# A change to a kernel

A Trainium2 kernel in raw Bass. Each change is traced through the code before it is run; then its result is given, and at the end why.

## The inputs

From the reference program:

~~~python
D_MODEL = 1024
BATCH = 1
SEQ = 1024
DEPTH = 1
DEC_BATCH = 8
DEC_SEQ = 8
PAST_LEN = 8192
PAGE_SIZE = 128
MIX_WIDTH = D_MODEL
WIDTH_A = MIX_WIDTH // 2
WIDTH_B = MIX_WIDTH - WIDTH_A
CHUNK = 128
HEADS_A = 8
HEAD_DIM_A = WIDTH_A // HEADS_A
POOL_WINDOWS = (2, 4, 8, 16)
POOL_GROUPS = len(POOL_WINDOWS)
POOL_GROUP_DIM = WIDTH_B // POOL_GROUPS
POOL_HIST = max(POOL_WINDOWS) - 1
PROJ_WIDTH = 2 * WIDTH_A + WIDTH_B
N_MEM = 256
X_HEADS = 4
X_HEAD_DIM = D_MODEL // X_HEADS
N_EXPERT_GROUPS = 4
EXPERTS_PER_GROUP = 4
N_EXPERTS = N_EXPERT_GROUPS * EXPERTS_PER_GROUP
TOP_K_INNER = 2
D_EXPERT = D_MODEL // 4
EPS = 1e-6
kernel_name = "hymba_gmlp_pool_hmoe_step"
~~~

The reference program's inputs, by name, type and shape:

~~~text
x_prompt: float32 [1, 1024, 1024]
x_sample: float32 [8, 8, 1024]
cache_mem_k: float32 [1, 8, 256, 4, 256]
cache_mem_v: float32 [1, 8, 256, 4, 256]
state_pool: float32 [1, 8, 15, 512]
mem_prompt: float32 [1, 256, 1024]
g_mix: float32 [1, 1024]
w_in: float32 [1, 1024, 1536]
g_v: float32 [1, 512]
w_s: float32 [1, 8, 128, 128]
b_s: float32 [1, 8, 128]
w_pool: float32 [1, 4, 128, 128]
s_pool: float32 [1, 512]
w_out: float32 [1, 1024, 1024]
g_mem: float32 [1024]
g_xattn: float32 [1, 1024]
w_xq: float32 [1, 1024, 1024]
w_xk: float32 [1, 1024, 1024]
w_xv: float32 [1, 1024, 1024]
w_xo: float32 [1, 1024, 1024]
g_ffn: float32 [1, 1024]
w_group: float32 [1, 1024, 4]
b_group: float32 [1, 4]
w_router: float32 [1, 1024, 16]
b_router: float32 [1, 16]
w_gate: float32 [1, 16, 1024, 256]
w_up: float32 [1, 16, 1024, 256]
w_down: float32 [1, 16, 256, 1024]
g_final: float32 [1024]
~~~

## The kernel

This version passes the check below. Parts that the changes do not touch are left out, as marked.

~~~python
from contextlib import ExitStack
import numpy as np
import concourse.bass as bass
from concourse import mybir
F32 = mybir.dt.float32
I32 = mybir.dt.int32
BF16 = mybir.dt.bfloat16
F32R = mybir.dt.float32r
ALU = mybir.AluOpType
ACT = mybir.ActivationFunctionType
AX_X = mybir.AxisListType.X
ds = bass.ds
P = 128
D = 1024
KC = D // P
SEQ = 1024
NB, NL = 8, 8
ROWS_S = NB * NL
NT = SEQ // P + 1
TS = NT - 1
WA = 512
HA, DHA = 8, 64
WINDOWS = (2, 4, 8, 16)
NG = len(WINDOWS)
HIST = max(WINDOWS) - 1
NM = 256
MC = NM // P
XH, XD = 4, 256
DC = XD // P
EG, EE = 4, 4
NE = EG * EE
# ... lines 32 to 34 left out
PAIRS = 2 * (SEQ + ROWS_S)
# ... lines 36 to 38 left out
NL2 = EG + NE
def banded():
    main = np.zeros((3, P, NG, P), np.float32)
    prev = np.zeros((2, P, NG, P), np.float32)
# ... lines 43 to 61 left out
class Sems:
    def __init__(self, nc, ctx, tag):
        self.nc, self.ctx, self.tag = nc, ctx, tag
    def __call__(self, name, n=None):
        if n is None:
            return self.ctx.enter_context(self.nc.semaphore(f"{self.tag}_{name}"))
        return [self(f"{name}{i}") for i in range(n)]
# ... lines 69 to 76 left out
def bcast(ap, n):
    return ap.rearrange("p (a o) -> p a o", o=1).to_broadcast([ap.shape[0], ap.shape[1], n])
def memory_block(nc, io, keep):
    with ExitStack() as ctx:
        sem = Sems(nc, keep["all"], "m")
        sb = lambda n, s, d=F32: ctx.enter_context(nc.sbuf_tensor("m_" + n, s, d))
        wv = sb("wv", [P, KC, D])
        wk = keep["wkq"]
        xin = sb("xin", [P, MC, D])
        xs = sb("xs", [P, MC, D])
        hT = sb("hT", [P, MC, KC, P])
        knat = sb("knat", [P, MC, D])
        junk = sb("junk", [P, D], BF16)
        st = sb("st", [P, 4 * MC])
        ps, ident, nhalf = keep["ps"], keep["ident"], keep["nhalf"]
        x_ld, wk_ld, wv_ld, c_ld, win_ld = sem("x_ld", MC), sem("wk_ld"), sem("wv_ld"), sem("c_ld"), keep["win_ld"]
        id_ok, sq_ok, r_ok, xs_ok = sem("id_ok"), sem("sq_ok"), sem("r_ok"), sem("xs_ok")
        tr_ok, hT_ok, k_ps, v_ps, kn_ok, vn_ok = (sem(n) for n in ("tr_ok", "hT_ok", "k_ps", "v_ps", "kn_ok", "vn_ok"))
        kT_ps, kT_ok, out_st = sem("kT_ps"), sem("kT_ok"), sem("out_st")
        block = ctx.enter_context(nc.Block())
        @block.sync
        def _(sp):
            for m in range(MC):
                sp.dma_start(xin[:, m, :], io["mem"][m * P:(m + 1) * P, :]).then_inc(x_ld[m], 16)
            sp.dma_start(keep["gcol"][:, :], io["gcol"]).then_inc(c_ld, 16)
# ... lines 102 to 107 stand in the diff
            for m in range(MC):
                sp.wait_ge(vn_ok, 2 * (m + 1))
                sp.dma_start(io["mem_v"][m * P:(m + 1) * P, :], keep["V"][:, m, :]).then_inc(out_st, 16)
            sp.wait_ge(out_st, 16 * 2 * MC)
        @block.gpsimd
        def _(pool):
            pool.memset(ident[:, :], 0.0).then_inc(id_ok, 1)
            pool.memset(nhalf[:, :], -0.5).then_inc(id_ok, 1)
            pool.wait_ge(id_ok, 2)
            pool.affine_select(out=ident[:, :], in_=ident[:, :], compare_op=ALU.not_equal, fill=1.0, base=0,
                               pattern=[[-1, P]], channel_multiplier=1).then_inc(id_ok, 1)
            for m in range(MC):
                pool.wait_ge(sq_ok, m + 1)
                pool.tensor_scalar(st[:, 4 * m + 1:4 * m + 2], st[:, 4 * m:4 * m + 1], 1.0 / D, EPS, ALU.mult,
# ... lines 122 to 126 left out
        def _(act):
            for m in range(MC):
                act.wait_ge(x_ld[m], 16)
                if m:
                    act.wait_ge(sq_ok, m)
                act.activation(junk[:, :], xin[:, m, :], ACT.Square, accum_out=st[:, 4 * m:4 * m + 1]).then_inc(sq_ok, 1)
            for m in range(MC):
                for h in range(2):
                    act.wait_ge(k_ps, 2 * m + h + 1)
                    act.copy(knat[:, m, h * 512:(h + 1) * 512], ps[:, 2 + 2 * m + h, :]).then_inc(kn_ok, 1)
            for m in range(MC):
                for h in range(2):
                    act.wait_ge(v_ps, 2 * m + h + 1)
                    bank = (6, 7, 2, 3)[2 * m + h]
                    act.copy(keep["V"][:, m, h * 512:(h + 1) * 512], ps[:, bank, :]).then_inc(vn_ok, 1)
        @block.vector
        def _(dve):
            dve.wait_ge(c_ld, 16)
            for m in range(MC):
                dve.wait_ge(r_ok, 2 * m + 2)
                dve.tensor_scalar(xs[:, m, :], xin[:, m, :], st[:, 4 * m + 2:4 * m + 3], None, ALU.mult).then_inc(xs_ok, 1)
            for m in range(MC):
                dve.wait_ge(tr_ok, m + 1)
                dve.tensor_tensor(hT[:, m, :, :], ps[:, 0:2, :].rearrange("p b (c t) -> p (b c) t", t=P),
# ... lines 151 to 156 left out
        def _(pe):
            pe.wait_ge(id_ok, 3)
            for m in range(MC):
# ... lines 160 to 162 left out
                for c in range(KC):
                    last = pe.transpose(ps[:, c // 4, c % 4 * P:(c % 4 + 1) * P], xs[:, m, c * P:(c + 1) * P], ident[:, :])
                last.then_inc(tr_ok, 1)
            def project(w, banks, done):
                for m in range(MC):
                    pe.wait_ge(hT_ok, m + 1)
                    for h in range(2):
                        for c in range(KC):
                            last = pe.matmul(ps[:, banks[2 * m + h], :], hT[:, m, c, :], w[:, c, h * 512:(h + 1) * 512],
                                             start=(c == 0), stop=(c == KC - 1))
                        last.then_inc(done, 1)
            pe.wait_ge(wk_ld, 16)
            project(wk, (2, 3, 4, 5), k_ps)
            pe.wait_ge(wv_ld, 16)
            pe.wait_ge(kn_ok, 2)
            project(wv, (6, 7, 2, 3), v_ps)
            pe.wait_ge(kn_ok, 4)
            for m in range(MC):
                if m:
                    pe.wait_ge(kT_ok, m)
                for c in range(KC):
# ... lines 184 to 205 stand in the diff
        z = [sb(f"z{i}", [P, WA]) for i in range(2)]
        u, vg, vn, a, poolT = (sb(n, [P, WA]) for n in ("u", "vg", "vn", "a", "poolT"))
        catT = sb("catT", [P, KC, P])
        junk, junkv = sb("junk", [P, D], BF16), sb("junkv", [P, WA], BF16)
# ... lines 210 to 226 stand in the diff
            def load_x(t, like):
                if like >= 2:
                    sp.wait_ge(xs_ok, t - 1)
                sp.dma_start(xin[:, like % 2, :], io["x"][ds(t * P, P), :]).then_inc(x_ld[like % 2], 16)
            def load_xr(t, like):
# ... lines 232 to 241 stand in the diff
            sp.dma_start(io["pool_s"][:, 0:HIST - NL, :], io["state"][:, NL:HIST, :]).then_inc(state_st, 16)
            def step(s, like):
                if like + 2 < NT:
                    load_x(s + 2, like + 2)
                if like >= 1:
                    sp.wait_ge(x1_ok, 2 * s)
                    sp.dma_start(x1_dram[ds((s - 1) * P, P), :], xr[:, (like - 1) % 2, :]).then_inc(x1_st[(like - 1) % 2], 16)
                if like + 1 < NT:
                    load_xr(s + 1, like + 1)
            steps(sp, step, NT + 1, 2, 6)
            sp.wait_ge(x1_st[0], 16 * 5)
            sp.wait_ge(x1_st[1], 16 * 4)
            sp.wait_ge(out_st, 16 * 4)
# ... lines 255 to 261 stand in the diff
                               pattern=[[0, HA], [1, ROWS_S]], channel_multiplier=-1).then_inc(mask_ok, 1)
            def x_rms(t, like):
                c = 4 * (like % 2)
                pool.wait_ge(sq_ok, t + 1)
                pool.tensor_scalar(st[:, c + 1:c + 2], st[:, c:c + 1], 1.0 / D, EPS, ALU.mult, ALU.add).then_inc(mean_ok, 1)
                pool.wait_ge(mean_ok, t + 1)
                if like >= 2:
                    pool.wait_ge(xs_ok, t - 1)
                pool.tensor_tensor(st[:, c + 2:c + 3], st[:, c + 1:c + 2], nhalf[:, :], ALU.pow).then_inc(r_ok, 1)
            x_rms(0, 0)
            x_rms(1, 1)
            def step(s, like):
                if like + 2 < NT:
                    x_rms(s + 2, like + 2)
                if like < NT:
                    pool.wait_ge(vsq_ok, s + 1)
                    pool.tensor_scalar(st[:, 9:10], st[:, 8:9], 1.0 / WA, EPS, ALU.mult, ALU.add).then_inc(vmean_ok, 1)
# ... lines 279 to 287 left out
                if like == TS:
                    pool.wait_ge(vn_ok, s + 1)
                    pool.dma_start(io["chunk_v_s"], vn[0:ROWS_S, :]).then_inc(out_st, 16)
                    pool.wait_ge(z_ok, s + 1)
                    pool.dma_start(io["pool_s"][:, HIST - NL:HIST, :], z[TS % 2][0:ROWS_S, :]).then_inc(out_st, 16)
# ... lines 293 to 295 left out
        def _(act):
            def square(t, like):
                act.wait_ge(x_ld[like % 2], 8 * (t - like % 2) + 16)
# ... lines 299 to 302 left out
                act.activation(junk[:, :], xin[:, like % 2, :], ACT.Square,
# ... lines 304 to 306 left out
            def step(s, like):
                if like >= 1:
# ... lines 309 to 311 left out
                    act.copy(poolT[:, :], ps[:, 6, :]).then_inc(poolT_ok, 1)
# ... lines 313 to 323 left out
                if like >= 1:
# ... lines 325 to 327 left out
                    act.copy(catT[:, 0:KC // 2, :], ps[:, 5, :].rearrange("p (c t) -> p c t", t=P)).then_inc(aT_ok, 1)
# ... lines 329 to 335 left out
        def _(dve):
            def scale(t, like):
# ... lines 338 to 340 left out
                dve.tensor_scalar(xs[:, like % 2, :], xin[:, like % 2, :], st[:, 4 * (like % 2) + 2:4 * (like % 2) + 3], None,
                                  ALU.mult).then_inc(xs_ok, 1)
            def read_hT(t, like):
# ... lines 344 to 346 left out
                dve.tensor_tensor(hT[like % 2][:, :, :], ps[:, 0:2, :].rearrange("p b (c t) -> p (b c) t", t=P),
# ... lines 348 to 351 left out
            def step(s, like):
# ... lines 353 to 368 left out
                if like < NT:
# ... lines 370 to 374 left out
                    dve.scalar_tensor_tensor(out=vn[:, :], in0=vg[:, :], scalar=st[:, 10:11], in1=gv[:, :],
                                             op0=ALU.mult, op1=ALU.mult).then_inc(vn_ok, 1)
                    dve.wait_ge(z_ps, s + 1)
                    if like >= 2:
                        dve.wait_ge(pool_ps, s)
                    dve.tensor_copy(z[like % 2][:, :], ps[:, 4, :]).then_inc(z_ok, 1)
                if like >= 1:
                    if like == 1:
                        dve.wait_ge(xr_ld[0], 16)
                    else:
                        par = (like - 1) % 2
                        dve.wait_ge(xr_ld[par], 8 * (s - 1 - par) + 16)
                    for h in range(2):
# ... lines 388 to 394 stand in the diff
            def turn(t, like):
                pe.wait_ge(xs_ok, t + 1)
                if like >= 1:
                    pe.wait_ge(hT_ok, t)
                for c in range(KC):
                    last = pe.transpose(ps[:, c // 4, c % 4 * P:(c % 4 + 1) * P], xs[:, like % 2, c * P:(c + 1) * P],
                                        ident[:, :])
                last.then_inc(tr_ps, 1)
            def project(s, like, bank, col, done):
                for c in range(KC):
                    last = pe.matmul(ps[:, bank, :], hT[like % 2][:, c, :], w_in[:, c, col:col + WA],
                                     start=(c == 0), stop=(c == KC - 1))
                last.then_inc(done, 1)
            def mix(t, like):
# ... lines 409 to 412 left out
                before = None if like == 0 else hist if like == TS else z[(like - 1) % 2]
                for g in range(NG):
                    cols = slice(g * P, (g + 1) * P)
                    last = pe.matmul(ps[:, 6, cols], z[like % 2][:, cols], band[:, var, g, :], start=True,
                                     stop=before is None)
                    if before is not None:
                        last = pe.matmul(ps[:, 6, cols], before[:, cols], bandp[:, 0 if like < TS else 1, g, :],
# ... lines 420 to 424 left out
                rows = P if like < TS else ROWS_S
                wt, b0 = (wsT, 0) if like < TS else (wsTs, P)
                pe.matmul(ps[0:rows, 5, :], bias[:, b0:b0 + rows], head_of[:, :], start=True, stop=False,
                          skip_group_check=True)
                for h in range(HA):
                    last = pe.matmul(ps[0:rows, 5, h * DHA:(h + 1) * DHA], wt[0:rows, h, 0:rows],
                                     vn[0:rows, h * DHA:(h + 1) * DHA], start=False, stop=(h == HA - 1),
                                     skip_group_check=True)
                last.then_inc(mix_ps, 1)
            def turn_mixed(t, like):
                pe.wait_ge(poolT_ok, t + 1)
                for g in range(NG):
                    last = pe.matmul(ps[:, 6, g * P:(g + 1) * P], w_pool[:, g, :], poolT[:, g * P:(g + 1) * P],
                                     start=True, stop=True)
                last.then_inc(y_ps, 1)
                pe.wait_ge(a_ok, t + 1)
                for c in range(WA // P):
                    last = pe.transpose(ps[:, 5, c * P:(c + 1) * P], a[:, c * P:(c + 1) * P], ident[:, :])
                last.then_inc(aT_ps, 1)
            def out(t, like):
                pe.wait_ge(aT_ok, t + 1)
                pe.wait_ge(y_ok, t + 1)
                for h in range(2):
                    if h == 0 and like >= 1:
                        pe.wait_ge(x1_ok, 2 * t)
                    for c in range(KC):
                        last = pe.matmul(ps[:, 7 if h == 0 else 5, :], catT[:, c, :], w_out[:, c, h * 512:(h + 1) * 512],
# ... lines 452 to 458 stand in the diff
                if like >= 1:
                    mix(s - 1, like - 1)
                if like + 1 < NT:
                    turn(s + 1, like + 1)
                if like < NT:
                    pe.wait_ge(hT_ok, s + 1)
                    if like >= 1:
                        pe.wait_ge(vg_ok, s)
                    project(s, like, 3, WA, v_ps)
                if like >= 1:
                    turn_mixed(s - 1, like - 1)
                if like < NT:
                    if like >= 1:
                        pe.wait_ge(z_ok, s)
                    project(s, like, 4, 2 * WA, z_ps)
# ... lines 474 to 476 left out
                if like >= 1:
                    if like == 1:
                        pe.wait_ge(wout_ld, 16)
# ... lines 480 to 511 left out
        bank = None
# ... lines 513 to 516 left out
def attention_block(nc, io, keep, x1_dram, y_dram):
    plan = attention_plan()
    PAIR = 2 * P
    SCALE = float(XD) ** -0.5
    with ExitStack() as ctx:
        sem = Sems(nc, keep["all"], "t")
        sb = lambda n, s, d=F32: ctx.enter_context(nc.sbuf_tensor("t_" + n, s, d))
        w_q, KT, V, X, ps, ident, nhalf = (keep[n] for n in ("wkq", "KT", "V", "x", "ps", "ident", "nhalf"))
        w_o = sb("w_o", [P, KC, D])
        hT, qT, pT, oT = (sb(n, [P, KC, PAIR]) for n in ("hT", "qT", "pT", "oT"))
# ... lines 527 to 530 left out
        qS, oS = sb("qS", [P, KC, ROWS_S]), sb("oS", [P, KC, ROWS_S])
# ... lines 532 to 535 left out
        NRING = 3
        xS_ld, x_ld, wo_ld, kv_ld, fill_st = sem("xS_ld"), sem("x_ld"), sem("wo_ld"), sem("kv_ld", NRING), sem("fill_st")
        sq_ok, r_ok, xs_ok = (sem(n) for n in ("sq_ok", "r_ok", "xs_ok"))
        done = {k: sem(k + "_ps") for k in ("th", "qs", "qst", "kv", "tps", "tp", "oT", "q", "sc", "ts", "out", "outs")}
        t_ok, rot_ok = sem("t_ok"), sem("rot_ok", 2)
        qS_ok, qT_ok, pT_ok, oT_ok, hT_ok, kv_ok, pS_ok = (
            sem(n) for n in ("qS_ok", "qT_ok", "pT_ok", "oT_ok", "hT_ok", "kv_ok", "pS_ok"))
        max_ok, nb_ok, exp_ok, inv_ok, p_ok = (sem(n) for n in ("max_ok", "nb_ok", "exp_ok", "inv_ok", "p_ok"))
# ... lines 544 to 556 left out
        block = ctx.enter_context(nc.Block())
        @block.sync
        def _(sp):
            def load_kv(i):
                if i >= NRING:
                    sp.wait_ge(done["kv"], i - NRING + 1)
                src = io["kc"][i] if i < NB else io["vc"][i - NB]
                sp.dma_start(ring[:, i % NRING, :], src).then_inc(kv_ld[i % NRING], 16)
            sp.dma_start(X[:, TS, :], x1_dram[TS * P:NT * P, :]).then_inc(xS_ld, 16)
            for t in range(TS):
                sp.dma_start(X[:, t, :], x1_dram[t * P:(t + 1) * P, :]).then_inc(x_ld, 16)
# ... lines 568 to 586 left out
        def _(act):
            def square(n):
                act.wait_ge(xS_ld if n == 0 else x_ld, 16 if n == 0 else 16 * TS)
# ... lines 590 to 593 left out
            def exps(k, cols, out, groups):
                act.wait_ge(nb_ok, k + 1)
                for g in range(groups):
                    last = act.activation(out[:, g * NM:(g + 1) * NM], cols[:, g * NM:(g + 1) * NM], ACT.Exp,
                                          bias=sm[:, 1, 4 * (k % 4) + g:4 * (k % 4) + g + 1], scale=SCALE,
# ... lines 599 to 602 left out
            for op, n, rot in plan:
# ... lines 604 to 607 left out
                elif kind == "qs":
                    act.wait_ge(done["qs"], n)
                    act.copy(E[0:ROWS_S, 0, op[1] * 512:(op[1] + 1) * 512], bank[0:ROWS_S, :]).then_inc(rot_ok[rot % 2], 1)
                elif kind == "qst":
                    act.wait_ge(done["qst"], 1)
                    act.copy(qS[:, :, :], bank.rearrange("p (c t) -> p c t", t=ROWS_S)).then_inc(rot_ok[rot % 2], 1)
                elif kind == "q":
# ... lines 615 to 617 left out
                    act.copy(qT[:, 2 * op[2]:2 * op[2] + 2, :], bank.rearrange("p (c t) -> p c t", t=PAIR)).then_inc(
                        rot_ok[rot % 2], 1)
                elif kind == "kv":
                    act.wait_ge(done["kv"], n)
                    if op[1] < NB:
                        b = op[1]
                        act.copy(sS[:, :, b * 32:(b + 1) * 32], bank[:, 0:64].rearrange("p (m r) -> p m r", m=MC)).then_inc(
                            rot_ok[rot % 2], 1)
                    else:
                        b = op[1] - NB
                        act.copy(oS[:, :, b * NL:(b + 1) * NL], bank[:, 0:64].rearrange("p (c r) -> p c r", r=NL)).then_inc(
# ... lines 629 to 637 left out
                elif kind == "tps":
                    act.wait_ge(done["tps"], 1)
                    act.copy(pS[:, :, :], bank.rearrange("p (m r) -> p m r", m=MC)).then_inc(rot_ok[rot % 2], 1)
        @block.vector
        def _(dve):
# ... lines 643 to 658 left out
            for op, n, rot in plan:
                kind = op[0]
                bank = None if rot is None else ps[:, 2 + rot % 2, :]
                if kind == "th":
# ... lines 663 to 669 left out
                    dve.tensor_tensor(hT[:, :, j * P:(j + 1) * P], ps[:, 0:2, :].rearrange("p b (c t) -> p (b c) t", t=P),
# ... lines 671 to 692 left out
                elif kind == "outs":
                    dve.wait_ge(done["outs"], n)
                    x = X[0:ROWS_S, TS, op[1] * 512:(op[1] + 1) * 512]
                    dve.tensor_tensor(x, x, bank[0:ROWS_S, :], ALU.add).then_inc(rot_ok[rot % 2], 1)
# ... lines 697 to 704 left out
        def _(pe):
            for op, n, rot in plan:
# ... lines 707 to 713 left out
                if kind == "th":
                    pe.wait_ge(xs_ok, op[1] + 1)
                    for c in range(KC):
                        last = pe.transpose(ps[:, c // 4, c % 4 * P:(c % 4 + 1) * P], xs[:, c * P:(c + 1) * P], ident[:, :])
                elif kind == "tp":
                    pe.wait_ge(p_ok, 2 * op[1] + op[2] + 1)
                    for c in range(KC):
                        last = pe.transpose(ps[:, c // 4, c % 4 * P:(c % 4 + 1) * P], E[:, op[2], c * P:(c + 1) * P],
                                            ident[:, :])
                elif kind == "qs":
                    pe.wait_ge(keep["wkq_ld"], 16)
                    pe.wait_ge(t_ok, TPOS[("th", 0)] + 1)
                    for k in range(KC):
                        last = pe.matmul(bank[0:ROWS_S, :], hT[:, k, 0:ROWS_S], w_q[:, k, op[1] * 512:(op[1] + 1) * 512],
                                         start=(k == 0), stop=(k == KC - 1))
                elif kind == "qst":
                    read_out(pe, lambda o: o[0] == "qs")
                    for c in range(KC):
                        last = pe.transpose(bank[:, c * ROWS_S:(c + 1) * ROWS_S], E[0:ROWS_S, 0, c * P:(c + 1) * P],
                                            ident[0:ROWS_S, 0:ROWS_S])
                elif kind == "q":
                    pe.wait_ge(t_ok, TPOS[("th", 2 * op[1] + 2)] + 1)
                    for i in range(2):
                        c = 2 * op[2] + i
                        for k in range(KC):
                            last = pe.matmul(bank[:, i * PAIR:(i + 1) * PAIR], w_q[:, k, c * P:(c + 1) * P], hT[:, k, :],
# ... lines 740 to 789 left out
                elif kind == "ts":
                    read_out(pe, lambda o: o[0] == "kv" and o[1] < NB)
                    for mc in range(MC):
                        for rg in range(2):
                            last = pe.transpose(bank[:, rg * NM + mc * P:rg * NM + (mc + 1) * P],
                                                sS[:, mc, rg * P:(rg + 1) * P], ident[:, :])
                elif kind == "tps":
                    read_out(pe, lambda o: o[0] == "ts")
                    for mc in range(MC):
                        for rg in range(2):
                            last = pe.transpose(bank[:, mc * NM + rg * P:mc * NM + (rg + 1) * P],
                                                ES[:, rg, mc * P:(mc + 1) * P], ident[:, :])
                elif kind == "outs":
                    if op[1] == 0:
                        read_out(pe, lambda o: o[0] == "kv" and o[1] >= NB)
                    for c in range(KC):
                        last = pe.matmul(bank[0:ROWS_S, :], oS[:, c, :], w_o[:, c, op[1] * 512:(op[1] + 1) * 512],
                                         start=(c == 0), stop=(c == KC - 1))
                last.then_inc(done[kind], 1)
def routing_block(nc, io, keep, h_dram):
    with ExitStack() as ctx:
        sem = Sems(nc, keep["all"], "r")
        sb = lambda n, s, d=F32: ctx.enter_context(nc.sbuf_tensor("r_" + n, s, d))
        X, ps, ident, nhalf = keep["x"], keep["ps"], keep["ident"], keep["nhalf"]
        POS, WT, IDX, TAB = (keep[n] for n in ("pos", "wt", "idx", "tab"))
# ... lines 815 to 819 left out
        wr = sb("wr", [P, KC, NL2])
        brow = sb("brow", [1, NL2])
        ones = sb("ones", [P, P])
        before = sb("before", [P, P])
# ... lines 824 to 826 left out
        hT = [sb(f"hT{i}", [P, KC, P]) for i in range(2)]
# ... lines 828 to 837 left out
        run = sb("run", [P, NT + 1, NE])
        rank = sb("rank", [P, NT, NE])
        big = sb("big", [P, K2, P])
        cmp9 = sb("cmp9", [P, NE, NTHR])
        tl, ea, eb, base = (sb(n, [P, NE]) for n in ("tl", "ea", "eb", "base"))
        rk, bk, fl, rr, tt, pf = (sb(n, [P, K2]) for n in ("rk", "bk", "fl", "rr", "tt", "pf"))
        cmp8 = sb("cmp8", [P, K2, NTHR - 1])
        A = sb("A", [P, K2, NTILE])
        te = sb("te", [P, NTILE, NE])
        tef = sb("tef", [P, NTILE])
        first, started, used = sb("first", [P, NTILE]), sb("started", [P, NTILE]), sb("used", [P, NE])
        tt32 = sb("tt32", [P, NTILE, NTILE])
        ones_ok, c_ld, h_st = sem("ones_ok"), sem("c_ld"), sem("h_st", XB)
        sq_ok, r_ok, xs_ok, tr_ps, hT_ok, lg_ps, lg_ok = (
# ... lines 852 to 858 stand in the diff
        fall4 = cst[:, 0:4]
        thr = cst[:, 4:4 + NTHR]
        itile = cst[:, 4 + NTHR:4 + NTHR + NTILE]
        irow = cst[:, 4 + NTHR + NTILE:]
        block = ctx.enter_context(nc.Block())
        @block.sync
        def _(sp):
            for dst, src in consts:
                sp.dma_start(dst, src).then_inc(c_ld, 16)
            for n in range(NT):
                sp.wait_ge(xs_ok, n + 1)
                sp.dma_start(h_dram[n * P:(n + 1) * P, :], xs[:, n % XB, :]).then_inc(h_st[n % XB], 16)
            for b in range(XB):
                sp.wait_ge(h_st[b], 16 * len(range(b, NT, XB)))
            sp.wait_ge(tab_ok, 1)
# ... lines 874 to 877 left out
        @block.gpsimd
        def _(pool):
            pool.memset(ones[:, :], 1.0).then_inc(ones_ok, 1)
            for n in range(NT):
                pool.wait_ge(sq_ok, n + 1)
                pool.tensor_scalar(st[:, 4 * n + 1:4 * n + 2], st[:, 4 * n:4 * n + 1], 1.0 / D, EPS, ALU.mult,
                                   ALU.add).then_inc(r_ok, 1)
                pool.wait_ge(r_ok, 2 * n + 1)
                pool.tensor_tensor(st[:, 4 * n + 2:4 * n + 3], st[:, 4 * n + 1:4 * n + 2], nhalf[:, :],
                                   ALU.pow).then_inc(r_ok, 1)
        @block.scalar
        def _(act):
            def square(n):
# ... lines 891 to 896 stand in the diff
                if n + AHEAD < NT:
                    square(n + AHEAD)
                act.wait_ge(tr_ps, n + 1)
# ... lines 900 to 905 stand in the diff
            act.activation(m["ex"][:, :], m["dm"][:, :], ACT.Exp).then_inc(ex_ok, 1)
        @block.tensor
# ... lines 908 to 917 stand in the diff
                pe.wait_ge(xs_ok, n + 1)
                if n >= 2:
                    pe.wait_ge(hT_ok, n - 1)
                for c in range(KC):
                    last = pe.transpose(ps[:, BT(n).start + c // 4, c % 4 * P:(c % 4 + 1) * P], xs[:, n % XB, c * P:(c + 1) * P],
                                        ident[:, :])
# ... lines 924 to 930 stand in the diff
            pe.matmul(ps[:, 4, 0:NT * NE], ones[:, :], Mf, start=True, stop=True).then_inc(cnt_ps, 1)
            pe.wait_ge(AB_ok, 1)
            for i in range(K2):
                last = pe.matmul(ps[:, 5, 0:NTILE], big[:, i, :], A[:, i, :], start=(i == 0), stop=(i == K2 - 1))
            last.then_inc(idx_ps, 1)
        @block.vector
        def _(dve):
            dve.wait_ge(c_ld, 16 * len(consts))
            for n in range(NT):
                dve.wait_ge(r_ok, 2 * n + 2)
                if n >= XB:
                    dve.wait_ge(tr_ps, n - XB + 1)
                    dve.wait_ge(h_st[n % XB], 16 * (n // XB))
                dve.scalar_tensor_tensor(out=xs[:, n % XB, :], in0=X[:, n, :], scalar=st[:, 4 * n + 2:4 * n + 3],
                                         in1=gffn[:, :], op0=ALU.mult, op1=ALU.mult).then_inc(xs_ok, 1)
            count = [0]
            def then(ins):
                count[0] += 1
# ... lines 949 to 956 stand in the diff
            v(d4[:, :, :], GL[:, :, :], bcast(m["gmax"][:, :], 4), ALU.subtract).then_inc(gd_ok, 1)
            f4 = fall4.rearrange("p (o n) -> p o n", o=1).to_broadcast([P, NT, 4])
            def first_of(out, x, top):
                then(v(t4a[:, :, :], x, bcast(top, 4), ALU.is_equal))
                then(v(t4a[:, :, :], t4a[:, :, :], f4, ALU.mult))
                then(r(m["km"][:, :], t4a[:, :, :], AX_X, ALU.max))
                then(v(out, t4a[:, :, :], bcast(m["km"][:, :], 4), ALU.is_equal))
            first_of(G1[:, :, :], GL[:, :, :], m["gmax"][:, :])
            dve.wait_ge(ge_ok, 1)
            then(r(m["gsum"][:, :], t4b[:, :, :], AX_X, ALU.add))
            then(dve.reciprocal(m["gp"][:, :], m["gsum"][:, :]))
            g1e = G1[:, :, :].rearrange("p t (g o) -> p t g o", o=1).to_broadcast([P, NT, EG, EE])
            then(v(prod[:, :, :, :], EL[:, :, :, :], g1e, ALU.mult))
            then(r(sel[:, :, :], prod[:, :, :, :].rearrange("p t g e -> p t e g"), AX_X, ALU.add))
# ... lines 971 to 983 left out
            for k in range(2):
                for g in range(EG):
                    last = v(M[:, k, :, g * EE:(g + 1) * EE], H[:, k, :, :],
                             G1[:, :, g:g + 1].to_broadcast([P, NT, EE]), ALU.mult)
# ... lines 988 to 995 left out
            then(v(cmp9[:, :, :], bcast(run[:, NT, :], NTHR), thr.rearrange("p (o n) -> p o n", o=1).to_broadcast(
# ... lines 997 to 999 left out
            src, dst = ea, eb
            for k in (1, 2, 4, 8):
                dve.tensor_copy(dst[:, 0:k], src[:, 0:k])
                then(v(dst[:, k:NE], src[:, k:NE], src[:, 0:NE - k], ALU.add))
                src, dst = dst, src
            end = src
            then(v(base[:, :], end[:, :], tl[:, :], ALU.subtract))
            then(dve.tensor_scalar(used[:, :], tl[:, :], 0.0, None, ALU.is_gt))
            over = lambda x: x.rearrange("p (o e) -> p o e", o=1).to_broadcast([P, NTILE, NE])
# ... lines 1009 to 1020 left out
            then(v(tt32[:, :, :], bcast(tef[:, :], NTILE), started[:, :].rearrange("p (o n) -> p o n", o=1).to_broadcast(
# ... lines 1022 to 1024 left out
            then(v(tef[:, :], end[:, NE - 1:NE].to_broadcast([P, NTILE]), itile, ALU.is_gt))
# ... lines 1026 to 1028 left out
            dve.sem_inc(tab_ok, 1)
            for k in range(2):
                then(v(prod[:, :, :, :].rearrange("p t g e -> p t (g e)"), M[:, k, :, :], rank[:, :, :], ALU.mult))
                then(r(rk[:, k * NT:(k + 1) * NT], prod[:, :, :, :].rearrange("p t g e -> p t (g e)"), AX_X, ALU.add))
                then(v(prod[:, :, :, :].rearrange("p t g e -> p t (g e)"), M[:, k, :, :],
                       base[:, :].rearrange("p (o e) -> p o e", o=1).to_broadcast([P, NT, NE]), ALU.mult))
                then(r(bk[:, k * NT:(k + 1) * NT], prod[:, :, :, :].rearrange("p t g e -> p t (g e)"), AX_X, ALU.add))
            then(v(cmp8[:, :, :], bcast(rk[:, :], NTHR - 1), thr[:, 1:NTHR].rearrange("p (o n) -> p o n", o=1).to_broadcast(
# ... lines 1037 to 1043 left out
            v(big[:, :, :], bcast(rr[:, :], P), irow.rearrange("p (o n) -> p o n", o=1).to_broadcast([P, K2, P]),
              ALU.is_equal)
            then(v(A[:, :, :], bcast(tt[:, :], NTILE), itile.rearrange("p (o n) -> p o n", o=1).to_broadcast(
# ... lines 1047 to 1058 left out
def experts_block(nc, io, keep, h_dram, y_dram):
    PIECE = FC * D
    assert 2 * PIECE == KC * 2 * FE
    with ExitStack() as ctx:
        sem = Sems(nc, keep["all"], "e")
        sb = lambda n, s, d=F32: ctx.enter_context(nc.sbuf_tensor("e_" + n, s, d))
        ps, ident, IDX, TAB = (keep[n] for n in ("ps", "ident", "idx", "tab"))
# ... lines 1066 to 1072 left out
        x_ld, y_st = sem("x_ld", 2), sem("y_st", 2)
        hi_ok, lo_ok = sem("hi_ok", 3), sem("lo_ok", 3)
        tr_ps, xTh_ok, xT_ok, gu_ps, sg_ok, a_ok, aT_ps, aTh_ok, aT_ok, dn_ps, y_ok = (
            sem(n) for n in ("tr_ps", "xTh_ok", "xT_ok", "gu_ps", "sg_ok", "a_ok", "aT_ps", "aTh_ok", "aT_ok", "dn_ps",
                             "y_ok"))
        block = ctx.enter_context(nc.Block())
# ... lines 1079 to 1106 left out
        def _(pool):
            def fetch(j):
                if j >= 2:
                    pool.wait_ge(tr_ps, j - 1)
                pool.indirect_dma_start(xg[:, j % 2, :], None, h_dram[:, :],
                                        bass.IndirectOffsetOnAxis(ap=IDX[:, j:j + 1], axis=0)).then_inc(x_ld[j % 2], 16)
# ... lines 1113 to 1119 left out
        def _(act):
            def round_piece(j, p):
                n = starts(act, j)
                with act.If(n >= 1):
                    free = act.value_load(TAB[0:1, 3, ds(j, 1)], min_val=1, max_val=NTILE + 1)
                    off = buffer(n)
                    for q in p:
# ... lines 1127 to 1131 left out
                        act.copy(Wh[:, ds(off + q * PIECE, PIECE)], raw[:, q, :]).then_inc(hi_ok[q], 1)
            def round_xT(j, like):
# ... lines 1134 to 1136 left out
                act.copy(xTh[like % 2][:, :, :], ps[:, 0:2, :].rearrange("p b (c t) -> p (b c) t", t=P)).then_inc(
# ... lines 1138 to 1142 left out
            def step(s, like):
# ... lines 1144 to 1152 left out
                if like < NTILE:
# ... lines 1154 to 1156 left out
                    act.copy(aTh[like % 2][:, :, :], ps[:, 6, 0:FC * P].rearrange("p (c t) -> p c t", t=P)).then_inc(
# ... lines 1158 to 1160 left out
                if like >= 1:
# ... lines 1162 to 1165 left out
                    act.copy(y[:, par, 0:512], ps[:, 4, :]).then_inc(y_ok, 1)
                    act.wait_ge(dn_ps, 2 * (s - 1) + 4)
                    act.copy(y[:, par, 512:D], ps[:, 5, :]).then_inc(y_ok, 1)
# ... lines 1169 to 1177 left out
            act.copy(sg[0:1, 0:1], ident[0:1, 0:1])
# ... lines 1179 to 1224 left out
        def _(pe):
            def turn(j, like):
                pe.wait_ge(x_ld[like % 2], 8 * (j - like % 2) + 16)
                if like >= 1:
                    pe.wait_ge(xT_ok, j)
                for c in range(KC):
                    last = pe.transpose(ps[:, c // 4, c % 4 * P:(c % 4 + 1) * P], xg[:, like % 2, c * P:(c + 1) * P],
                                        ident[:, :])
# ... lines 1233 to 1245 left out
            def turn_a(j, like):
# ... lines 1247 to 1249 left out
                for c in range(FC):
                    last = pe.transpose(ps[:, 6, c * P:(c + 1) * P], a[:, c * P:(c + 1) * P], ident[:, :])
# ... lines 1252 to 1278 left out
            for lo, hi in ((4, MIN_TILES - 1), (MIN_TILES - 1, NTILE - 2)):
                with pe.Fori(0, (hi - lo) // 2) as i:
                    s = 2 * i + lo
                    n = [started(pe, s - 1), started(pe, s)]
                    with ExitStack() as maybe:
                        if lo > 4:
                            maybe.enter_context(pe.If(n[0] >= 1))
                        step(s, 4, n[0], n[1])
                        if lo > 4:
                            maybe.enter_context(pe.If(n[1] >= 1))
# ... lines 1289 to 1293 left out
def combine_block(nc, io, keep, y_dram):
    with ExitStack() as ctx:
        sem = Sems(nc, keep["all"], "c")
        sb = lambda n, s, d=F32: ctx.enter_context(nc.sbuf_tensor("c_" + n, s, d))
# ... lines 1298 to 1304 left out
        g_ld, y_ld, o_st = sem("g_ld"), sem("y_ld", NBF), sem("o_st", NBF)
        x0_ok, x_ok, sq_ok, r_ok, o_ok = (sem(n) for n in ("x0_ok", "x_ok", "sq_ok", "r_ok", "o_ok"))
        block = ctx.enter_context(nc.Block())
        @block.sync
        def _(sp):
            sp.dma_start(gf[:, :], io["g_final"].to_broadcast([P, D])).then_inc(g_ld, 16)
            for t in range(NT):
# ... lines 1312 to 1314 left out
                else:
                    sp.dma_start(io["y_s"], o[0:ROWS_S, t % NBF, :]).then_inc(o_st[t % NBF], 16)
# ... lines 1317 to 1364 left out
def build(nc, io):
# ... lines 1366 to 1368 left out
    with ExitStack() as ctx:
        sb = lambda c, n, s, d=F32: c.enter_context(nc.sbuf_tensor(n, s, d))
        keep = {"all": ctx}
        keep["ps"] = ctx.enter_context(nc.psum_tensor("ps", [P, 8, 512], F32))
        keep["ident"] = sb(ctx, "ident", [P, P])
        keep["nhalf"] = sb(ctx, "nhalf", [P, 1])
        keep["gcol"] = sb(ctx, "gcol", [P, 4 * KC + NG])
        keep["win_ld"] = ctx.enter_context(nc.semaphore("win_ld"))
        keep["wkq_ld"] = ctx.enter_context(nc.semaphore("wkq_ld"))
        keep["pos"] = sb(ctx, "pos", [P, 2 * NT], I32)
        keep["wt"] = sb(ctx, "wt", [P, 2, NT])
        keep["idx"] = sb(ctx, "idx", [P, NTILE], I32)
        keep["tab"] = sb(ctx, "tab", [P, 5, NTILE], I32)
        with ExitStack() as att:
            keep["V"] = sb(att, "V", [P, MC, D])
            keep["KT"] = sb(att, "KT", [P, KC, NM])
# ... lines 1385 to 1390 stand in the diff
            x_at -= x_at % 64
            keep["x"] = nc.alloc_sbuf_tensor_at("x", [P, NT, D], F32, offset=x_at)
            attention_block(nc, io, keep, x1_dram, y_dram)
        keep["raw"] = sb(ctx, "raw", [P, 3, FC * D])
        keep["w_ld"] = [ctx.enter_context(nc.semaphore(f"w_ld{p}")) for p in range(3)]
        routing_block(nc, io, keep, h_dram)
        experts_block(nc, io, keep, h_dram, y_dram)
        combine_block(nc, io, keep, y_dram)
def kernel(**inputs):
    import concourse.bacc as bacc
    from concourse.bass_utils import run_bass_kernel_spmd
    np_in = {k: np.asarray(v) for k, v in inputs.items()}
    nc = bacc.Bacc("TRN2", target_bir_lowering=False, num_devices=1)
    arrays, io = {}, {}
    def give(name, a):
        a = np.ascontiguousarray(a)
        arrays["in_" + name] = a
        io[name] = nc.dram_tensor("in_" + name, a.shape, mybir.dt.from_np(a.dtype), kind="ExternalInput").ap()
# ... lines 1409 to 1413 left out
    x[SEQ:SEQ + ROWS_S] = np_in["x_sample"].reshape(ROWS_S, D)
    give("x", x)
    give("mem", np_in["mem_prompt"][0])
    gcol = np.concatenate([np_in[n].reshape(KC, P).T for n in ("g_mem", "g_mix", "g_xattn", "g_ffn")]
                          + [np_in["s_pool"].reshape(NG, P).T], axis=1)
# ... lines 1419 to 1422 left out
    give("wsT", w_s.transpose(2, 0, 1))
    wsTs = np.zeros((ROWS_S, HA, ROWS_S), f)
    for b in range(NB):
        wsTs[b * NL:(b + 1) * NL, :, b * NL:(b + 1) * NL] = w_s[:, 0:NL, 0:NL].transpose(2, 0, 1)
    give("wsTs", wsTs)
    band, bandp = banded()
    give("band", band.transpose(1, 0, 2, 3))
    give("bandp", bandp.transpose(1, 0, 2, 3))
    give("w_pool", np_in["w_pool"][0].transpose(1, 0, 2))
    give("g_v", np_in["g_v"])
    b_s = np_in["b_s"][0]
    give("bias", np.concatenate([b_s] + [b_s[:, 0:NL]] * NB, axis=1))
    give("head_of", np.repeat(np.eye(HA, dtype=f), DHA, axis=1))
    hist = np.zeros((P, WA), f)
    hist[0:NB * HIST] = np_in["state_pool"][0].reshape(NB * HIST, WA)
    give("hist", hist)
# ... lines 1439 to 1447 left out
    give("before", np.triu(np.ones((P, P), f), 1))
    give("cst", np.concatenate([np.arange(4, 0, -1), P * np.arange(NT), np.arange(NTILE), np.arange(P)]).astype(f)[None])
    real = (np.arange(NT * P) < SEQ + ROWS_S).astype(f)
# ... lines 1451 to 1454 left out
    outs = [("y_p", (1, SEQ, D)), ("y_s", (NB, NL, D)), ("mem_k", (1, 1, NM, XH, XD)), ("mem_v", (1, 1, NM, XH, XD)),
            ("chunk_v_p", (1, 1, P, HA, DHA)), ("chunk_v_s", (1, NB, NL, HA, DHA)), ("pool_p", (1, 1, HIST, WA)),
            ("pool_s", (1, NB, HIST, WA))]
# ... lines 1458 to 1460 left out
    for n, s in outs:
        io[n] = nc.dram_tensor("out_" + n, s, F32, kind="ExternalOutput").ap().rearrange(views[n])
# ... lines 1463 to 1465 left out
~~~

## The check

Each version is built for the chip and then run in the instruction-level simulator with its race detector on. The run must end, and the outputs must be finite and agree with the reference within bounds. A version can fail by a data race, a semaphore race, a deadlock, NaN or inf, wrong values, a read of memory that it has not written, or a refusal by the build. The simulator fills memory that was never written with NaN and refuses most reads of bytes that still belong to an earlier tile.

## Change 1, to the kernel above

~~~diff
--- before.py
+++ after.py
@@ -102,6 +102,7 @@
             sp.dma_start(wk[:, :, :], io["w_xk"]).then_inc(wk_ld, 16)
             sp.dma_start(wv[:, :, :], io["w_xv"]).then_inc(wv_ld, 16)
             sp.dma_start(keep["w_in"][:, :, :], io["w_in"]).then_inc(win_ld, 16)
+            load_mixing_buffers(sp, io, keep)
             for m in range(MC):
                 sp.wait_ge(kn_ok, 2 * (m + 1))
                 sp.dma_start(io["mem_k"][m * P:(m + 1) * P, :], knat[:, m, :]).then_inc(out_st, 16)
@@ -184,22 +185,39 @@
                     last = pe.transpose(ps[:, 4 + c // 4, c % 4 * P:(c % 4 + 1) * P], knat[:, m, c * P:(c + 1) * P],
                                         ident[:, :])
                 last.then_inc(kT_ps, 1)
+def mixing_buffers(nc, ctx, io, keep):
+    sb = lambda n, s: keep.update({n: ctx.enter_context(nc.sbuf_tensor("a_" + n, s, F32))})
+    sb("wsT", [P, HA, P])
+    sb("wsTs", [ROWS_S, HA, ROWS_S])
+    sb("band", [P, 3, NG, P])
+    sb("bandp", [P, 2, NG, P])
+    sb("w_pool", [P, NG, P])
+    sb("gv", [P, WA])
+    sb("bias", [HA, P + ROWS_S])
+    sb("head_of", [HA, WA])
+    sb("hist", [P, WA])
+    sb("xin", [P, 2, D])
+    sem = Sems(nc, keep["all"], "a")
+    keep["x_ld"], keep["mix_ld"] = sem("x_ld", 2), sem("mix_ld")
+def load_mixing_buffers(sp, io, keep):
+    for t in range(2):
+        sp.dma_start(keep["xin"][:, t, :], io["x"][t * P:(t + 1) * P, :]).then_inc(keep["x_ld"][t], 16)
+    consts = [(keep["wsT"][:, :, :], io["wsT"]), (keep["wsTs"][:, :, :], io["wsTs"]),
+              (keep["band"][:, :, :, :], io["band"]), (keep["bandp"][:, :, :, :], io["bandp"]),
+              (keep["w_pool"][:, :, :], io["w_pool"]), (keep["gv"][:, :], io["g_v"].to_broadcast([P, WA])),
+              (keep["bias"][:, :], io["bias"]), (keep["head_of"][:, :], io["head_of"]), (keep["hist"][:, :], io["hist"])]
+    for dst, src in consts:
+        sp.dma_start(dst, src).then_inc(keep["mix_ld"], 16)
+    keep["mix_loads"] = len(consts)
 def mixing_block(nc, io, keep, x1_dram):
     with ExitStack() as ctx:
         sem = Sems(nc, keep["all"], "a")
         sb = lambda n, s, d=F32: ctx.enter_context(nc.sbuf_tensor("a_" + n, s, d))
         w_in, ps, ident, nhalf = keep["w_in"], keep["ps"], keep["ident"], keep["nhalf"]
         w_out = sb("w_out", [P, KC, D])
-        wsT = sb("wsT", [P, HA, P])
-        wsTs = sb("wsTs", [ROWS_S, HA, ROWS_S])
-        band = sb("band", [P, 3, NG, P])
-        bandp = sb("bandp", [P, 2, NG, P])
-        w_pool = sb("w_pool", [P, NG, P])
-        gv = sb("gv", [P, WA])
-        bias = sb("bias", [HA, P + ROWS_S])
-        head_of = sb("head_of", [HA, WA])
-        hist = sb("hist", [P, WA])
-        xin = sb("xin", [P, 2, D])
+        (wsT, wsTs, band, bandp, w_pool, gv, bias, head_of, hist, xin, x_ld, mix_ld) = (
+            keep[n] for n in ("wsT", "wsTs", "band", "bandp", "w_pool", "gv", "bias", "head_of", "hist", "xin", "x_ld",
+                              "mix_ld"))
         xr = sb("xr", [P, 2, D])
         xs = sb("xs", [P, 2, D])
         hT = [sb(f"hT{i}", [P, KC, P]) for i in range(2)]
@@ -210,17 +228,13 @@
         st = sb("st", [P, 16])
         gmix, spool = keep["gcol"][:, KC:2 * KC], keep["gcol"][:, 4 * KC:4 * KC + NG]
         win_ld = keep["win_ld"]
-        wout_ld, mix_ld, x_ld, xr_ld, x1_st = sem("wout_ld"), sem("mix_ld"), sem("x_ld", 2), sem("xr_ld", 2), sem("x1_st", 2)
+        wout_ld, xr_ld, x1_st = sem("wout_ld"), sem("xr_ld", 2), sem("x1_st", 2)
         (mask_ok, sq_ok, mean_ok, r_ok, xs_ok, tr_ps, hT_ok, v_ps, z_ps, u_ps, vg_ok, vsq_ok, vmean_ok, vr_ok, vn_ok, z_ok,
          u_ok, pool_ps, mix_ps, poolT_ok, a_ok, y_ps, aT_ps, y_ok, aT_ok, out_ps, x1_ok, out_st) = (
             sem(n) for n in ("mask_ok", "sq_ok", "mean_ok", "r_ok", "xs_ok", "tr_ps", "hT_ok", "v_ps", "z_ps", "u_ps",
                              "vg_ok", "vsq_ok", "vmean_ok", "vr_ok", "vn_ok", "z_ok", "u_ok", "pool_ps", "mix_ps",
                              "poolT_ok", "a_ok", "y_ps", "aT_ps", "y_ok", "aT_ok", "out_ps", "x1_ok", "out_st"))
         wkq_ld, state_st = keep["wkq_ld"], sem("state_st")
-        consts = [(wsT[:, :, :], io["wsT"]), (wsTs[:, :, :], io["wsTs"]), (band[:, :, :, :], io["band"]),
-                  (bandp[:, :, :, :], io["bandp"]), (w_pool[:, :, :], io["w_pool"]),
-                  (gv[:, :], io["g_v"].to_broadcast([P, WA])), (bias[:, :], io["bias"]), (head_of[:, :], io["head_of"]),
-                  (hist[:, :], io["hist"])]
         block = ctx.enter_context(nc.Block())
         @block.sync
         def _(sp):
@@ -232,10 +246,6 @@
                 if like >= 2:
                     sp.wait_ge(x1_st[like % 2], 8 * (t - like % 2))
                 sp.dma_start(xr[:, like % 2, :], io["x"][ds(t * P, P), :]).then_inc(xr_ld[like % 2], 16)
-            load_x(0, 0)
-            load_x(1, 1)
-            for dst, src in consts:
-                sp.dma_start(dst, src).then_inc(mix_ld, 16)
             sp.dma_start(w_out[:, :, :], io["w_out"]).then_inc(wout_ld, 16)
             load_xr(0, 0)
             sp.dma_start(keep["wkq"][:, :, :], io["w_xq"]).then_inc(wkq_ld, 16)
@@ -255,7 +265,7 @@
             sp.wait_ge(state_st, 16)
         @block.gpsimd
         def _(pool):
-            pool.wait_ge(mix_ld, 16 * len(consts))
+            pool.wait_ge(mix_ld, 16 * keep["mix_loads"])
             pool.affine_select(out=wsT[:, :, :], in_=wsT[:, :, :], compare_op=ALU.is_ge, fill=0.0, base=0,
                                pattern=[[0, HA], [1, P]], channel_multiplier=-1).then_inc(mask_ok, 1)
             pool.affine_select(out=wsTs[:, :, :], in_=wsTs[:, :, :], compare_op=ALU.is_ge, fill=0.0, base=0,
@@ -388,7 +398,7 @@
                         dve.wait_ge(out_ps, 2 * s - 1 + h)
                         half = xr[:, (like - 1) % 2, h * 512:(h + 1) * 512]
                         dve.tensor_tensor(half, half, ps[:, 7 if h == 0 else 5, :], ALU.add).then_inc(x1_ok, 1)
-            dve.wait_ge(mix_ld, 16 * len(consts))
+            dve.wait_ge(mix_ld, 16 * keep["mix_loads"])
             steps(dve, step, NT + 1, 2, 6)
         @block.tensor
         def _(pe):
@@ -452,7 +462,7 @@
                                          start=(c == 0), stop=(c == KC - 1))
                     last.then_inc(out_ps, 1)
             turn(0, 0)
-            pe.wait_ge(mix_ld, 16 * len(consts))
+            pe.wait_ge(mix_ld, 16 * keep["mix_loads"])
             pe.wait_ge(mask_ok, 2)
             pe.wait_ge(win_ld, 16)
             def step(s, like):
@@ -852,7 +862,8 @@
             sem(n) for n in ("sq_ok", "r_ok", "xs_ok", "tr_ps", "hT_ok", "lg_ps", "lg_ok"))
         step_ok, gd_ok, ge_ok, dm_ok, ex_ok, M_ok, cnt_ps, AB_ok, idx_ps = (
             sem(n) for n in ("step_ok", "gd_ok", "ge_ok", "dm_ok", "ex_ok", "M_ok", "cnt_ps", "AB_ok", "idx_ps"))
-        tab_ok = sem("tab_ok")
+        tab_ok, lgT_ok, lgt_ps = sem("tab_ok"), sem("lgT_ok"), sem("lgt_ps")
+        lgT = sb("lgT", [NL2, NT, P])
         consts = [(gffn[:, :], io["g_ffn"].to_broadcast([P, D])), (wr[:, :, :], io["w_r"]), (brow[:, :], io["b_r"]),
                   (before[:, :], io["before"]), (cst[:, :], io["cst"].to_broadcast([P, 4 + NTHR + NTILE + P])),
                   (tok[:, :, :], io["tok"])]
@@ -891,6 +902,9 @@
                 if n:
                     act.wait_ge(sq_ok, n)
                 act.activation(junk[:, :], X[:, n, :], ACT.Square, accum_out=st[:, 4 * n:4 * n + 1]).then_inc(sq_ok, 1)
+            def copy_logits(n):
+                act.wait_ge(lg_ps, n + 1)
+                act.copy(lgT[:, n, :], ps[0:NL2, 2 + n % 3, 0:P]).then_inc(lgT_ok, 1)
             for n in range(AHEAD):
                 square(n)
             for n in range(NT):
@@ -900,6 +914,10 @@
                 if n >= 2:
                     act.wait_ge(lg_ps, n - 1)
                 act.copy(hT[n % 2][:, :, :], ps[:, BT(n), :].rearrange("p b (c t) -> p (b c) t", t=P)).then_inc(hT_ok, 1)
+                if n >= 2:
+                    copy_logits(n - 2)
+            copy_logits(NT - 2)
+            copy_logits(NT - 1)
             act.wait_ge(gd_ok, 1)
             act.activation(t4b[:, :, :], d4[:, :, :], ACT.Exp).then_inc(ge_ok, 1)
             act.wait_ge(dm_ok, 1)
@@ -908,10 +926,15 @@
         def _(pe):
             def logits(n):
                 pe.wait_ge(hT_ok, n + 1)
-                out = ps[:, 2, n * NL2:(n + 1) * NL2]
+                if n >= 3:
+                    pe.wait_ge(lgT_ok, n - 2)
+                out = ps[0:NL2, 2 + n % 3, 0:P]
                 for c in range(KC):
-                    pe.matmul(out, hT[n % 2][:, c, :], wr[:, c, :], start=(c == 0), stop=False)
-                pe.matmul(out, ones[0:1, :], brow[:, :], start=False, stop=True).then_inc(lg_ps, 1)
+                    pe.matmul(out, wr[:, c, :], hT[n % 2][:, c, :], start=(c == 0), stop=False)
+                pe.matmul(out, brow[:, :], ones[0:1, :], start=False, stop=True).then_inc(lg_ps, 1)
+            def turn_logits(n):
+                pe.wait_ge(lgT_ok, n + 1)
+                pe.transpose(ps[:, 5, n * NL2:(n + 1) * NL2], lgT[:, n, :], ident[0:NL2, 0:NL2]).then_inc(lgt_ps, 1)
             pe.wait_ge(c_ld, 16 * len(consts))
             pe.wait_ge(ones_ok, 1)
             for n in range(NT):
@@ -924,7 +947,11 @@
                 last.then_inc(tr_ps, 1)
                 if n:
                     logits(n - 1)
+                if n >= 3:
+                    turn_logits(n - 3)
             logits(NT - 1)
+            for n in range(NT - 3, NT):
+                turn_logits(n)
             pe.wait_ge(M_ok, 1)
             Mf = Ms[:, :, :].rearrange("p t e -> p (t e)")
             pe.matmul(ps[:, 3, 0:NT * NE], before[:, :], Mf, start=True, stop=True)
@@ -949,8 +976,8 @@
                 ins.then_inc(step_ok, 1)
                 dve.wait_ge(step_ok, count[0])
             v, r = dve.tensor_tensor, dve.tensor_reduce
-            dve.wait_ge(lg_ps, NT)
-            lg = ps[:, 2, 0:NT * NL2].rearrange("p (t n) -> p t n", n=NL2)
+            dve.wait_ge(lgt_ps, NT)
+            lg = ps[:, 5, 0:NT * NL2].rearrange("p (t n) -> p t n", n=NL2)
             dve.tensor_copy(EL[:, :, :, :].rearrange("p t g e -> p t (g e)"), lg[:, :, EG:NL2])
             then(dve.tensor_copy(GL[:, :, :], lg[:, :, 0:EG]))
             then(r(m["gmax"][:, :], GL[:, :, :], AX_X, ALU.max))
@@ -1385,6 +1412,7 @@
             keep["wkq"] = sb(att, "wkq", [P, KC, D])
             with ExitStack() as mix:
                 keep["w_in"] = sb(mix, "w_in", [P, KC, 3 * WA])
+                mixing_buffers(nc, mix, io, keep)
                 memory_block(nc, io, keep)
                 mixing_block(nc, io, keep, x1_dram)
             x_at = nc.sbuf_usable_end - NT * D * 4 - 64
~~~

### Trace

**1. The hunks in order.**
- `memory_block`, sync: one added call, `load_mixing_buffers(sp, io, keep)`.
- New `mixing_buffers` and `load_mixing_buffers`: ten SBUF tensors, semaphores `x_ld` (two) and `mix_ld`, eleven DMAs, and `keep["mix_loads"]`.
- `mixing_block`: takes those names from `keep`. Its own tensors, `x_ld`, `mix_ld`, `consts` and initial loads go. Three waits now use `keep["mix_loads"]`.
- `routing_block`: new `lgT` [20, 9, 128], `lgT_ok`, `lgt_ps`. Logits move from bank 2 as [128, 20] to banks 2 to 4 as [20, 128]. Act copies them out, PE transposes them into bank 5, and DVE reads bank 5.
- `build`: calls `mixing_buffers(nc, mix, io, keep)` before `memory_block`.

**2. Names and counts.** Does `keep["mix_loads"]` exist before it is read? It is set while the memory block's sync body is emitted, and `mixing_block` is called after `memory_block` returns. The list holds nine entries, so the waits ask for 144 and nine DMAs give 9 × 16 = 144. Only the full total is awaited, as the Trainium skill requires of a semaphore shared by DMAs in flight. The tensors "a_xin" and the rest are made once, as are the semaphores "a_x_ld0", "a_x_ld1" and "a_mix_ld", because the old `sem("mix_ld")` and `sem("x_ld", 2)` were removed.

**3. Space during the memory block.** Ten tensors are now live earlier: 4 + 2 + 6 + 4 + 2 + 2 + 0.75 + 2 + 2 + 8 = 32.75 KiB. The memory block's own tensors are `wv` 32, `xin` 8, `xs` 8, `hT` 8, `knat` 8 and `junk` 2, about 66 KiB. The mixing block holds the same shared tensors plus `w_out` 32, `xr` 8, `xs` 8, `hT` 8, `z` 4, five 2 KiB tensors, `catT` 4 and junk 3, about 77 KiB. Its total is unchanged from the version that fitted, and the memory block's is some 11 KiB lower.

**4. Lifetime of the moved buffers.** Could memory-block scratch overlap a DMA still landing in `keep["xin"]`? The buffers enter `mix` before the memory block's nested stack and leave only when `mix` closes, after `mixing_block`. Their addresses are never shared with "m_" tensors. Nothing in the memory block reads them.

**5. `x_ld` counts.** Tile 0 adds 16 to `x_ld[0]` and tile 1 adds 16 to `x_ld[1]`, both from sync. Act waits `8 * (t - like % 2) + 16`: t=0 gives 16, t=1 gives 16, t=2 gives 32, t=8 gives 80. Tile 2 is loaded by `load_x(2, 2)` after `sp.wait_ge(xs_ok, 1)`, so the second increment of `x_ld[0]` follows the first scale, which needed the square of tile 0. Tile 8 is the fifth load on parity 0, 5 × 16 = 80. The increments cannot be confused.

**6. Readers of the constants.** GpSimd waits for `mix_ld` before `affine_select` on `wsT` and `wsTs`. PE waits for `mix_ld` and `mask_ok` 2. DVE waits for `mix_ld` before its steps. A DMA crossing the block end is covered by these waits, since the semaphores live in `keep["all"]`.

**7. New logits matmul.** `pe.matmul(out, wr[:, c, :], hT[n % 2][:, c, :], ...)` has stationary [128, 20] and moving [128, 128], so the output is [20, 128], which is `ps[0:NL2, 2 + n % 3, 0:P]`. The bias matmul has `brow` [1, 20] stationary and `ones[0:1, :]` [1, 128] moving, again [20, 128]. `brow` is under `c_ld` and `ones` under `ones_ok`. One group is open per bank, with `start` at c=0, so the clearing of bits over the bank cannot hurt another group.

**8. Bank rotation.** Tiles 0, 3, 6 use bank 2; tiles 1, 4, 7 bank 3; tiles 2, 5, 8 bank 4. `logits(3)` waits `lgT_ok` 1, the copy of tile 0. `logits(5)` waits 3, the copy of tile 2. `logits(8)` waits 6, the copy of tile 5. Each bank is emptied before PE writes it again, and while Act reads one bank PE writes another.

**9. Do PE and Act block each other?** PE at iteration n does `turn(n)`, `logits(n-1)`, `turn_logits(n-3)`.
- n=3: `logits(2)` needs `hT_ok` 3, Act iteration 2. `turn_logits(0)` needs `lgT_ok` 1, also Act iteration 2, after `copy_logits(0)`, which needs `lg_ps` 1 from PE iteration 1.
- n=6: `logits(5)` needs `hT_ok` 6 and `lgT_ok` 3. The former is Act iteration 5, which needs `tr_ps` 6 and `lg_ps` 4, from PE iterations 5 and 4. `turn_logits(3)` needs `lgT_ok` 4, the same Act iteration.
- End: Act iteration 8 needs `tr_ps` 9 and `lg_ps` 7, then copies tile 6. PE runs `logits(8)` with `hT_ok` 9, then `turn_logits(6)`. Act's tail copies 7 and 8 need `lg_ps` 8 and 9, both issued before PE's tail transposes.

Every wait points backwards, so no cycle forms. `turn_logits` runs six times inside the loop and three after: `lgt_ps` reaches 9 = NT.

**10. The transpose.** Input `lgT[:, n, :]` is [20, 128], the identity is `ident[0:20, 0:20]`, and the output is [128, 20] fp32 at columns 20n to 20n+19 of bank 5. The last tile ends at column 179, below 512. Input and identity both start at partition 0. Each transpose may clear written-bits, but not data, and none accumulates. DVE waits for all nine, so no read meets a PE write. Columns 0 to 3 and 4 to 19 keep the split into `GL` and `EL`.

**11. Reuse of banks 3, 4 and 5 later.** The count matmuls write banks 3 and 4. PE has by then waited `lgT_ok` 9 in `turn_logits(8)`, so Act's reads are complete. The index matmul writes bank 5 after `AB_ok`. The `EL` copy out of bank 5 carries no increment; is it finished? The Trainium skill makes VectorE's queue strict FIFO and says a next op that is not held starts earlier, so issue order alone is thin. However, the second copy (`GL`) and dozens of `then` steps complete before `AB_ok`; a later step reads `EL` into `prod`, long after it was written.

**12. Banks of `BT(n)`.** The definition is among omitted lines. PE's data transposes fill two banks there. Printed lines show banks 2, 3, 4 and 5 for the other uses; a pair touching 3 to 5 would collide with the new tiles. The omitted line decides and is not guessed at. Nothing printed shows an overlap.

**13. `hT` reuse and `lgT` space.** Act overwrites `hT[n % 2]` after `lg_ps` n-1, incremented by the last matmul of `logits(n-2)`. `lgT` adds 4608 bytes per partition to a block from which `wkq`, `w_in` and `V` have gone; the growth is small. Two more semaphores are added.

**14. Weighing.** No printed line yields a fault. The riskiest new access is the three-bank rotation read by Act, closed by `pe.wait_ge(lgT_ok, n - 2)`; the reuse of bank 5 comes next, ordered by `AB_ok`. The remaining doubt is the unseen `BT`. The forecast is that this version passes.

Verdict before the run: it passes the check (chance of passing: 85 in 100).

### Result

The version passed the check.

## Why change 1 passed

A near version failed with a data race:

~~~text
PsumBankConflict: PSUM bank conflict (core 0): Activation READ(ps) and the earlier PE WRITE(ps) both use PSUM bank 2, partitions 0-31, and nothing orders them: the earlier instruction is PE instruction #1742 and engine Activation is only synchronized with PE instructions through #1734.
Prior Instruction I-3345 :  PE Matmult out=[dt.float32@ps_set+1152:[[4096, 20], [1, 128]]] in=[dt.float32@r_hT1_set+896:[[1024, 128], [1, 128]], dt.float32@r_wr_set+140:[[160, 128], [1, 20]]] start_tensor_calc=False stop_tensor_calc=False tile_size=(128, 32) tile_position=(0, 0) 
[cut]
~~~

From that version to this one:

~~~diff
--- before.py
+++ after.py
@@ -905,5 +905,5 @@
             def copy_logits(n):
                 act.wait_ge(lg_ps, n + 1)
-                act.copy(lgT[:, n, :], ps[0:NL2, 2 + n // 4, n % 4 * P:(n % 4 + 1) * P]).then_inc(lgT_ok, 1)
+                act.copy(lgT[:, n, :], ps[0:NL2, 2 + n % 3, 0:P]).then_inc(lgT_ok, 1)
             for n in range(AHEAD):
                 square(n)
@@ -927,5 +927,7 @@
             def logits(n):
                 pe.wait_ge(hT_ok, n + 1)
-                out = ps[0:NL2, 2 + n // 4, n % 4 * P:(n % 4 + 1) * P]
+                if n >= 3:
+                    pe.wait_ge(lgT_ok, n - 2)
+                out = ps[0:NL2, 2 + n % 3, 0:P]
                 for c in range(KC):
                     pe.matmul(out, wr[:, c, :], hT[n % 2][:, c, :], start=(c == 0), stop=False)
~~~

The weak place is the new hand-over of logits through PSUM: PE writes `ps[0:NL2, 2 + n % 3, 0:P]` while Act copies earlier tiles out. Consecutive tiles now use banks 2, 3 and 4, so Act copying tile n-2 and PE writing tile n-1 are in different banks. A bank returns three tiles later, and `pe.wait_ge(lgT_ok, n - 2)` holds that write: `logits(3)` waits for 1, the copy of tile 0.

The near version put four tiles in one bank with `2 + n // 4` and had no wait. Its message names a PE write at `ps_set+1152`. That is 2 × 512 + 128, tile 1 in bank 2, with `r_hT1_set+896` and `r_wr_set+140`, so c = 7. The Act read is not located within the bank; it is likely `copy_logits(0)`. Act is synchronized through #1734, and #1742 is eight PE instructions later, which fits the eight matmuls c = 0 to 7 of `logits(1)`.

The rule comes from the message and the Trainium skill's PSUM page: two engines on one bank and quadrant must be ordered, even on disjoint columns. The page says the chip raises an error and a colliding read mostly returns wrong data; the near version was not run on a chip.

The trace in hindsight. The forecast was right. Step 8 decided it: the three-bank rotation is what the near version lacked, and step 14 named it as the riskiest access. Recounted: 32.75 KiB of moved buffers, 144 for `mix_ld`, 80 for tile 8 and `lgt_ps` 9 all hold. Step 12 rested on the left-out definition of `BT(n)`; the pass settles that its banks raised no conflict in the simulator. Step 11's doubt about the `EL` copy, which has no increment of its own, gave no fault in that run; the pass does not settle it for the chip.

To carry over. When a change makes one engine drain PSUM tiles while PE writes later ones, map each tile to its bank and check that no undrained tile shares a bank and quadrant with the tile being written, unless its drain waits for the last of those writes, and that every reuse waits for the drain. Disjoint columns do not help.
